# A change to a kernel

A Trainium2 kernel in raw Bass. Each change is traced through the code before it is run; then its result is given, and at the end why.

## The inputs

From the reference program:

~~~python
D_MODEL = 2048
BATCH = 1
SEQ = 256
DEPTH = 1
MEM_LEN = 256
MEM_HEADS = 4
MEM_HEAD_DIM = D_MODEL // MEM_HEADS
SC_W = D_MODEL // 4
SC_K = 3
RW_HEAD_DIM = 64
RW_W = D_MODEL // 4
RW_HEADS = RW_W // RW_HEAD_DIM
RW_LORA_W = 96
RW_LORA_A = 96
RW_LORA_G = 256
RW_DECAY_SCALE = math.exp(-0.5)
RW_LN_EPS = 64e-5
RET_HEADS = 4
RET_DK = 128
RET_DV = 2 * RET_DK
RET_CHUNK = 128
RET_LN_EPS = 1e-5
NSA_HEADS = 8
NSA_KV_HEADS = 2
NSA_DH = 64
NSA_GROUP = NSA_HEADS // NSA_KV_HEADS
CMP_LEN = 32
CMP_STRIDE = 16
CMP_HIDDEN = 256
SEL_BLOCK = 64
SEL_TOP = 16
WINDOW = 512
Q_BLOCK = 128
FFN_DIM = 5632
FFN_K = 3
ROPE_THETA = 10000.0
EPS = 1e-6
N_BRANCH = 4
SC_SIZES = (SC_W, SC_W, SC_W)
RW_SIZES = (RW_W, RW_W, RW_W, RW_LORA_W, RW_LORA_A, RW_LORA_G)
RET_SIZES = (RET_HEADS * RET_DK, RET_HEADS * RET_DK, RET_HEADS * RET_DV, RET_HEADS * RET_DV)
NSA_SIZES = (NSA_HEADS * NSA_DH,) + (NSA_KV_HEADS * NSA_DH,) * 6 + (NSA_HEADS * 3,)
GATE_SIZES = (D_MODEL,) * N_BRANCH
~~~

The reference program's inputs, by name, type and shape:

~~~text
x: float32 [1, 256, 2048]
mem: float32 [1, 256, 2048]
positions: int32 [1, 256]
ln_mix_pre: float32 [1, 2048]
ln_mix_post: float32 [1, 2048]
ln_mem_q: float32 [1, 2048]
ln_mem_kv: float32 [1, 2048]
ln_mem_post: float32 [1, 2048]
ln_ffn_pre: float32 [1, 2048]
ln_ffn_post: float32 [1, 2048]
w_in: float32 [1, 2048, 16088]
sc_conv: float32 [1, 3, 512]
rw_mu: float32 [1, 1984]
rw_w0: float32 [1, 512]
rw_w2: float32 [1, 96, 512]
rw_a0: float32 [1, 512]
rw_a2: float32 [1, 96, 512]
rw_g2: float32 [1, 256, 512]
rw_k_k: float32 [1, 512]
rw_k_a: float32 [1, 512]
rw_r_k: float32 [1, 8, 64]
rw_lnx_g: float32 [1, 512]
rw_lnx_b: float32 [1, 512]
nsa_cmp_pos: float32 [1, 2, 32, 64]
nsa_cmp_w1: float32 [1, 2, 2048, 256]
nsa_cmp_w2: float32 [1, 2, 256, 64]
w_branch: float32 [1, 2560, 2048]
w_out: float32 [1, 2048, 2048]
mem_wq: float32 [1, 2048, 2048]
mem_wkv: float32 [1, 2048, 4096]
mem_wo: float32 [1, 2048, 2048]
ffn_w_up: float32 [1, 2048, 11264]
ffn_conv_w: float32 [1, 3, 11264]
ffn_conv_b: float32 [1, 11264]
ffn_w_down: float32 [1, 5632, 2048]
~~~

## The kernel

This version passes the check below. Parts that the changes do not touch are left out, as marked.

~~~python
import math
from contextlib import ExitStack
import numpy as np
import concourse.bass as bass
from concourse import mybir
D = 2048
T = 256
P = 128
KT = D // P
MEM_HEADS, MEM_DH = 4, 512
RW_TILES, RW_CH = 4, 64
NCH = T // RW_CH
# ... lines 13 to 67 left out
    at, out = {}, 0
    for k, v in cols.items():
        at[k] = (out, v.shape[1])
# ... lines 71 to 76 left out
VEC_AT = {}
# ... lines 78 to 81 left out
MIX = ([("rw", i) for i in (4, 5, 6, 7, 0, 1, 2, 3, 8, 9, 10, 11)] + [("zw", 0), ("za", 0), ("rw", 12), ("rw", 13)]
# ... lines 83 to 87 left out
AT = {}
for _n, _c in enumerate(MIX):
    AT[_c] = _n
def token_pair(n):
# ... lines 92 to 97 stand in the diff
M_WOUT = M_LOOP + 6 * (KT - G0_TILES)
# ... lines 99 to 112 left out
def program(nc, A, const_dram, decay_dram, const_at, out):
    f32, i32 = mybir.dt.float32, mybir.dt.int32
    ALU, ACT, AX = mybir.AluOpType, mybir.ActivationFunctionType, mybir.AxisListType
    MUL, ADD, SUB, MAX, MIN = ALU.mult, ALU.add, ALU.subtract, ALU.max, ALU.min
    ctx = ExitStack()
    with ctx:
        def sb(name, shape, dt=f32):
            return ctx.enter_context(nc.sbuf_tensor(name, shape, dt))
        sems = {}
        def sem(name):
            if name not in sems:
                sems[name] = ctx.enter_context(nc.semaphore(name))
            return sems[name]
# ... lines 126 to 130 left out
        rstd = sb("rstd", [P, T])
        small = sb("small", [P, 400])
# ... lines 133 to 140 left out
        raw = part(0, 2, 2, 8, P)
        wsplit = [partr(8192, 2, 8, P), partr(10240, 2, 8, P), partr(4096, 2, 8, P), partr(6144, 2, 8, P)]
        H = partr(12288, KT, 2 * T)
# ... lines 144 to 147 left out
        def cc(name):
            a, n = const_at[name]
            return cst[:, a:a + n]
        def vv(name, i=0, n=1, rows=P):
            a, _ = VEC_AT[name]
            return vec[0:rows, a + i:a + i + n]
# ... lines 154 to 156 left out
        bank = ctx.enter_context(nc.psum_tensor("bank", [P, 2, 512], f32))
        big = bank[:, :, 0:T]
        sm = ctx.enter_context(nc.psum_tensor("sm", [P, 6, 512], f32))
        A0 = 22272
        xT, sq0 = slab(8208, 4096, T), slab(12304, 4096, T)
        kmul = slab(17424, 1024).rearrange("p (a b t) -> p a b t", a=2, b=2)
        ones = slab(22288, 128)
        posf, posi = slab(23056, 256), part(A0 + 23312, T, dt=i32)
        zp = slab(0, 4112, 257)
# ... lines 166 to 171 left out
        scb = slab(19472, 1536).rearrange("p (b s t) -> p b s t", b=2, t=T)
        sct = slab(21008, 256)
        kvr = slab(21264, 1536, T)
        qn = slab(23056, 1024, T)
# ... lines 176 to 199 left out
        gtok = small[:, 32:80].rearrange("p (s c) -> p s c", s=2)
        hidK = small[:, 80:140].rearrange("p (k c) -> p k c", k=2)
        kc0, kcr, krt = small[:, 140:170], small[:, 170:200], small[:, 200:230]
# ... lines 203 to 209 stand in the diff
        pcT = scr[0:64, :].rearrange("p (q t) -> p q t", q=4)
        pu = slab(19472, 768)
        pT = slab(20240, 768)
        rqk = slab(2048, 2048, T)
        rv = slab(12304, 2048).rearrange("p (s c) -> p s c", s=2)
        rg = slab(0, 2048, T)
# ... lines 216 to 220 left out
        g0 = slab(23056, 1024 * G0_TILES).rearrange("p (k j t) -> p k j t", k=G0_TILES, t=T)
# ... lines 222 to 224 left out
        gts = part(28416, 2, 4, T)
        res = part(16384, KT, T)
# ... lines 227 to 240 left out
        yT = part(45328, KT, T)
# ... lines 242 to 244 left out
        def bc(ap, n):
            return ap.unsqueeze(1).to_broadcast([ap.shape[0], n, ap.shape[1]])
        def bl(ap, n):
            return ap.unsqueeze(2).to_broadcast([ap.shape[0], ap.shape[1], n])
# ... lines 249 to 251 left out
            return (sem("half_used"), 2 * (M_DOWN + 11 * quad + 10) + 2) if n else (sem("y_mm"), quad + 1)
# ... lines 253 to 259 stand in the diff
                cols = w.shape[1]
# ... lines 261 to 270 stand in the diff
                        load(base + j, sources[j](i), lambda k, v: i * (k * per) + v)
            for n, (what, i) in enumerate(MIX):
                if n == AT[("rv", 2)]:
                    sp.wait_ge(sem("rw_y_mm"), NCH)
                    sp.dma_start(decay.rearrange("p h c -> p (h c)"), decay_dram).then_inc(sem("decay_loaded"), 16)
# ... lines 276 to 282 stand in the diff
                    sp.dma_start(lora[:, 2:4, :], A["lora_g"]).then_inc(sem("lora_loaded"), 16)
                    sp.dma_start(arena[:, 27152:27536], A["w_cmp2"]).then_inc(sem("lora_loaded"), 16)
# ... lines 285 to 292 left out
            for j in range(KT):
                load(M_WOUT + j, A["w_out"][j], one)
                if j == 1:
                    sp.wait_ge(sem("half_used"), 2 * (M_WOUT - 3) + 2)
                    sp.dma_start(memn, A["memT"]).then_inc(sem("mem_loaded"), 16)
                if j == 3:
                    sp.wait_ge(sem("merged"), KT)
                    sp.dma_start(res, A["xT"]).then_inc(sem("x_loaded0"), 16)
# ... lines 301 to 305 left out
            for j in range(8, 11 * QUADS):
                if j == 8:
                    sp.wait_ge(sem("res_T"), 8)
# ... lines 309 to 315 left out
        def _(pe):
            outd, half_used, lo_done = sem("chunk_out"), sem("half_used"), sem("lo_done")
# ... lines 318 to 336 left out
            def mix_half(n, h):
                what = MIX[n][0]
                if h == 0 and n >= 2:
                    pe.wait_ge(outd, n - 1)
# ... lines 341 to 343 left out
                if h == 0 and what == "cmp":
                    pe.wait_ge(sem("blk_low"), MIX[n][1] // 2 + 1)
                b = bank[:, n % 2, :]
                w = wsplit[(2 * n + h) % 4]
                pe.wait_ge(sem("hi_done"), 2 * n + h + 1)
                for term in ("high", "low") if h == 0 else ("low", "high"):
                    if term == "low":
                        pe.wait_ge(lo_done, 2 * n + h + 1)
                    for k in range(8):
# ... lines 353 to 357 left out
                        else:
                            dst, x = (b[:, 30:60], blk2[:, 0, c:c + 30]) if what == "cmp" \
                                else (b[:, T:2 * T], H[:, 8 * h + k, 0:T])
# ... lines 361 to 372 stand in the diff
                return mm
            at_half = [4]
            def go(n, h=0):
                while at_half[0] < 2 * n + h:
                    mix_half(*divmod(at_half[0], 2))
                    at_half[0] += 1
# ... lines 379 to 396 left out
                                             M1=M1, M2=M2, L2=L2, Vc=Zv).items()}
# ... lines 398 to 403 stand in the diff
                                   cc("ident")[96:120, 96:120], start=True, stop=True)
# ... lines 405 to 461 left out
            def four(base, off, fn):
                rows = [slice(64 * h, 64 * h + 64) for h in range(2)]
# ... lines 464 to 500 left out
            def rw_var():
                pe.wait_ge(sem("rw_ysq"), 1)
                for j in range(2):
# ... lines 504 to 517 stand in the diff
                mm.then_inc(sem("nsa_rope_mm"), 1)
# ... lines 519 to 545 left out
            def nsa_rot_kc():
# ... lines 547 to 553 stand in the diff
                    mm = pe.matmul(sm[:, 4 + j, :], cc("rot64"), qn[:, 2 * j:2 * j + 2, :], start=True, stop=True)
# ... lines 555 to 588 left out
            def unit_pv(u):
# ... lines 590 to 606 left out
                                   skip_group_check=True)
# ... lines 608 to 613 stand in the diff
            def ret_scores():
# ... lines 615 to 628 left out
            def ret_sum(src, need, val, name):
                pe.wait_ge(sem(need), val)
                for h in range(4):
                    for j in range(2):
# ... lines 633 to 640 stand in the diff
                first_high(1, q)
                if q == 1:
                    first_low(0, 0).then_inc(half_used, 1)
# ... lines 644 to 652 stand in the diff
            rw_g()
# ... lines 654 to 747 left out
            prod_out = sem("prod_out")
            one = lambda k, v: v
            def high_products(m, h, at, x, k0, n, dst, start, stop=False):
                pe.wait_ge(sem("hi_done"), at(2, 2 * m + h + 1))
# ... lines 752 to 921 left out
                    mm.then_inc(sem("norm_mm"), 1)
# ... lines 923 to 972 left out
        def _(act):
            outd = sem("chunk_out")
            act.sem_inc(sem("prod_out"), 2)
            act.dma_start(vec[:, :], A["vec"]).then_inc(sem("gains_loaded"), 16)
            cp, idt = ACT.Copy, ACT.Identity
            def std(k):
                act.wait_ge(sem("norm_mm"), k)
                act.activation(rstd[:, :], sm[:, 5, 0:T], ACT.Sqrt, bias=small[:, 391:392], scale=1.0 / D) \
# ... lines 981 to 990 stand in the diff
                act.wait_ge(half_loaded[2 * (m % 2) + h], at(8, 16 * (m // 2 + 1)))
                if m >= 2:
                    act.wait_ge(half_used, at(2, 2 * m + h - 3))
# ... lines 994 to 1011 stand in the diff
                if what == "rv" and i % 2 == 0:
# ... lines 1013 to 1015 left out
                if what == "cmp":
# ... lines 1017 to 1023 stand in the diff
                    k, z = divmod(at_half[0], 2)
                    at_half[0] += 1
                    if z == 0:
                        if k:
                            high(k + 1, 1, one, width(k + 1, 1))
                        if token_pair(k):
                            mix_cross(k - 1)
                    else:
                        high(k + 2, 0, one, width(k + 2, 0))
                        if not token_pair(k + 1):
                            mix_cross(k)
# ... lines 1035 to 1042 left out
            def rw_kk_norm():
                act.wait_ge(sem("rw_kk_mm"), 1)
# ... lines 1045 to 1051 stand in the diff
            def rw_zg():
# ... lines 1053 to 1063 left out
            def rw_exps():
                act.wait_ge(sem("rw_cum"), 3)
                act.activation(dW, cs, ACT.Exp, scale=-RW_DECAY)
                act.activation(sig, sig, ACT.Exp, scale=-RW_DECAY).then_inc(sem("rw_exps"), 1)
                act.wait_ge(sem("rw_exps"), 1)
                act.activation(cs, cs, ACT.Exp, scale=RW_DECAY).then_inc(sem("rw_exps"), 1)
            def rw_gout():
                act.wait_ge(sem("rw_g_mm"), 1)
                act.activation(gl, sm[:, 0:2, :].rearrange("p b t -> p (b t)"), cp).then_inc(sem("rw_g_out"), 1)
# ... lines 1073 to 1144 left out
            def unit_pT(u):
# ... lines 1146 to 1149 left out
                act.activation(pT[:, 512:768], sm[:, 3, 0:256], cp).then_inc(sem("nsa_pT"), 1)
                if u % 2 == 0 and u:
                    unit_o(u // 2 - 1)
            def unit_o(q):
                act.wait_ge(sem("nsa_pv_mm"), 2 * q + 2)
                act.activation(obr_nsa[:, q, :], sm[:, 4 + q % 2, 0:T], cp).then_inc(sem("nsa_o"), 1)
            def obr_high(src, n, x, name, need):
                act.wait_ge(sem(name), need)
                act.activation(X2[:, x:x + n, 0:T], src, cp).then_inc(sem("obr_high"), 1)
# ... lines 1159 to 1162 left out
            def ret_sq():
                act.wait_ge(sem("ret_vector"), 2)
                act.activation(osq, oc, ACT.Square).then_inc(sem("ret_scalar"), 1)
            def ret_std():
# ... lines 1167 to 1182 stand in the diff
            go(17)
# ... lines 1184 to 1254 left out
            def cross_out(m, at, b):
                act.wait_ge(half_used, at(2, 2 * m + 2))
                act.activation(cross[:, b, :], bank[:, b, T:2 * T], cp).then_inc(sem("cross_out"), 1)
            def branch_cross(m, at, x):
                act.wait_ge(half_used, at(2, 2 * m + 2))
                act.activation(bcross[:, x], sm[:, 2 * x:2 * x + 2, T:2 * T], cp).then_inc(sem("branch_cross"), 1)
# ... lines 1261 to 1273 left out
            def merge(i, tiles):
                at = lambda k, v: i * (12 * k) + v
                for t in range(tiles):
                    for j in range(6):
                        m = M_LOOP + 6 * t + j
                        high(m + 2, 0, at)
                        if j < 4:
# ... lines 1281 to 1287 stand in the diff
                            merged_high(3)
                        high(m + 2, 1, at)
# ... lines 1290 to 1314 left out
            for j in range(KT):
# ... lines 1316 to 1318 left out
                elif 4 <= j < 12 and j % 2 == 0:
                    q = j // 2 - 2
                    act.wait_ge(sem("res_ready"), q + 1)
                    act.activation(yT[:, 4 * q:4 * q + 4, :], res[:, 4 * q:4 * q + 4, :], ACT.Square) \
                       .then_inc(sem("res_sq"), 1)
# ... lines 1324 to 1330 stand in the diff
                with act.Fori(0, count) as i:
# ... lines 1332 to 1341 left out
            def turned(h):
                act.wait_ge(sem("ma_T_mm"), h + 1)
                act.activation(pmT[:, h % 2].rearrange("p s t -> p (s t)"), sm[:, 2, :], cp).then_inc(sem("ma_pT"), 1)
# ... lines 1345 to 1348 left out
            for j in range(0, KT, 2):
# ... lines 1350 to 1353 left out
                act.activation(cross[:, 0, :], bank[:, 0, T:2 * T], cp).then_inc(sem("cross_out"), 1)
# ... lines 1355 to 1378 left out
            act.wait_ge(sem("norm_mm"), 5)
            act.activation(root5, sm[:, 5, 0:T], ACT.Sqrt, bias=small[:, 391:392], scale=1.0 / D) \
               .then_inc(sem("norm_std"), 1)
# ... lines 1382 to 1414 left out
                        act.activation(rstd[:, :], rstd[:, :], ACT.Sqrt).then_inc(sem("norm_std"), 1)
# ... lines 1416 to 1468 left out
        def _(pool):
# ... lines 1470 to 1474 left out
            pool.memset(small[:, 391:392], EPS).then_inc(sem("eps_set"), 1)
            pool.memset(ones, 1.0).then_inc(sem("eps_set"), 1)
            pool.memset(kcx, 0.0).then_inc(sem("zeroed"), 1)
            pool.memset(zp[:, :, 0:1], 0.0).then_inc(sem("zeroed"), 1)
            pool.memset(seg, 1.0).then_inc(sem("zeroed"), 1)
            pool.wait_ge(sem("zeroed"), 3)
# ... lines 1481 to 1487 stand in the diff
            pool.wait_ge(sem("rw_kk"), 1)
# ... lines 1489 to 1499 left out
            pool.memset(kx, 0.0).then_inc(sem("zeroed"), 1)
# ... lines 1501 to 1507 stand in the diff
                link(pool.tensor_tensor(x[:, 1:], x[:, 1:], t[:, :T - 1], ADD))
# ... lines 1509 to 1519 left out
            pool.tensor_copy(hidV[:, :, :, 1, :].rearrange("p k g c -> p (k g) c"),
# ... lines 1521 to 1527 stand in the diff
                for q in range(1, 4):
                    pool.wait_ge(sem(need), first + q)
                    ins = pool.tensor_tensor(x[:, 0:4, :], x[:, 0:4, :], x[:, 4 * q:4 * q + 4, :], ADD)
# ... lines 1531 to 1534 left out
            def y_tile(step, i, n, value, tile):
                squares, sums = y_base[step]
                pool.wait_ge(sem("prod_out"), value)
# ... lines 1538 to 1548 left out
            pool.wait_ge(sem("prod_out"), M_WO - R_OFF)
# ... lines 1550 to 1569 left out
        def _(dve):
# ... lines 1571 to 1575 left out
            def mark(ins, name, n):
                ins.then_inc(sem(name), 1)
                dve.wait_ge(sem(name), n)
            stt, tt, ts = dve.scalar_tensor_tensor, dve.tensor_tensor, dve.tensor_scalar
            def inv_std(k):
                dve.wait_ge(sem("norm_std"), k)
                link(dve.reciprocal(rstd[:, :], rstd[:, :]))
            def scaled_quarter(dst, src, q, name, done, n):
                for k in range(4 * q, 4 * q + 4):
                    mm = stt(dst[:, k, :], src[:, k, :], vv(name, k), rstd[:, :], MUL, MUL)
# ... lines 1586 to 1592 stand in the diff
                return (((4, 4), (8, 4))[m % 2])[h] if M_BR <= m < M_LOOP else 8
            def token_shift(m):
                a, b, rows, _ = SHIFTS[m]
# ... lines 1596 to 1599 left out
            def evict(n):
                dve.wait_ge(sem("mix_cross"), n + 1)
                what, i = MIX[n]
                rows, s, c = P, bank[:, n % 2, 0:T], cross[:, n % 2, :]
                if what == "rw":
                    d = zp[:, i if i < 12 else i + 2, 1:257]
                elif what == "zw":
                    d, rows = zp[:, 12, 1:257], 96
                elif what == "za":
                    d, rows = zp[:, 13, 1:257], 120
# ... lines 1610 to 1615 left out
                elif what == "cmp":
                    kv, ht = divmod(i, 2)
# ... lines 1618 to 1634 left out
                elif what == "rg":
                    if i == 0:
                        dve.wait_ge(sem("nsa_cmpT_mm"), 1)
# ... lines 1638 to 1644 stand in the diff
                    k, z = divmod(at_half[0], 2)
                    at_half[0] += 1
                    if z == 0:
                        if k:
                            low(k + 1, 1, one, width(k + 1, 1))
                        if token_pair(k):
                            evict(k - 1)
                    else:
# ... lines 1653 to 1711 stand in the diff
            go(10)
            link(reciprocals(bonus, 3))
            go(10, 1)
            mark(tt(kk, kk, bonus, MUL), "rw_cum", 1)
# ... lines 1716 to 1721 stand in the diff
            ts(trig[:, 0], bc(posf[:, :], 2), cc("inv_ret"), None, MUL)
            go(11, 1)
            link(ts(trig[:, 1], bc(posf[:, :], 2), cc("inv_nsa"), None, MUL))
# ... lines 1725 to 1738 stand in the diff
            go(15)
            link(stt(tf, kf, -TWO_PI[1], tf, MUL, ADD))
# ... lines 1741 to 1746 stand in the diff
            dve.wait_ge(sem("gate_mm"), 1)
# ... lines 1748 to 1758 left out
            mark(stt(Zk, tmp, 1.0, Zk, ADD, MUL), "rw_cum", 4)
            go(18, 1)
# ... lines 1761 to 1766 stand in the diff
                mm = stt(s4(Zr)[:, i, :], s4(Zr)[:, i, :], vv("rw_r_k", i), s4(Zk)[:, i, :], MUL, MUL)
            mark(mm, "rw_ready", 1)
# ... lines 1769 to 1784 left out
            stt(g16(M1), quarter[:, :, 1, :], -1.0, bc(cc("incl"), 16), MUL, MUL)
            mark(dve.tensor_copy(g16(Nm), quarter[:, :, 0, :]), "rw_s_out", 1)
# ... lines 1787 to 1792 stand in the diff
            mark(masked(M2, quarter[:, :, 1, :], "incl"), "rw_s_out", 2)
# ... lines 1794 to 1798 left out
            mark(tt(g16(Zm), bc(cc("eye64"), 16), g16(Zm), SUB), "rw_x_ready", 1)
# ... lines 1800 to 1805 stand in the diff
            def level2(n):
# ... lines 1807 to 1812 left out
            def nsa_blocks(kv):
                dve.wait_ge(sem("nsa_dup_mm"), 1)
                src = sm[:, 4 + kv, :].rearrange("p (g c l o) -> p g c l o", g=2, l=8, o=2)
# ... lines 1816 to 1824 left out
            def blk_low(kv):
                dve.wait_ge(sem("blk_high"), kv + 1)
                tt(blk2[:, 1, 480 * kv:480 * kv + 480], blk[:, kv].rearrange("p i g c -> p (i g c)"),
                   blk2[:, 0, 480 * kv:480 * kv + 480].bitcast(f32), SUB).then_inc(sem("blk_low"), 1)
# ... lines 1829 to 1870 left out
            def cmp_arg():
                dve.wait_ge(sem("nsa_cmps_mm"), 1)
                src = sm[:, 4, 0:240].rearrange("p (q s h c) -> p q s h c", q=4, s=2, h=2)
# ... lines 1874 to 1919 left out
            go(27, 1)
# ... lines 1921 to 1930 stand in the diff
            level2(4)
# ... lines 1932 to 1938 left out
# ... lines 1939 to 1944 stand in the diff
# ... lines 1945 to 1964 left out
# ... lines 1965 to 1970 stand in the diff
# ... lines 1971 to 1986 left out
# ... lines 1987 to 1993 stand in the diff
# ... lines 1994 to 1996 left out
            link(tt(rt2, sm[:, 0:4, :].rearrange("p b (i t) -> p (b i) t", t=T), bc(trig[:, 0, 1, :], 8), MUL))
            go(60, 1)
# ... lines 1999 to 2004 stand in the diff
# ... lines 2005 to 2009 left out
            for j in range(2):
# ... lines 2011 to 2016 stand in the diff
# ... lines 2017 to 2033 left out
# ... lines 2034 to 2044 stand in the diff
                tt(X2[:, s, T:2 * T], sm[:, 3:5, :].rearrange("p b (k t) -> p (b k) t", t=T),
                   X2[:, s, 0:T].bitcast(f32), SUB).then_inc(sem("ma_o"), 1)
            def add_cross(dst, number, b):
                dve.wait_ge(sem("cross_out"), number)
                tt(dst, bank[:, b:b + 1, 0:T], cross[:, b:b + 1, :], ADD).then_inc(sem("prod_out"), 1)
# ... lines 2050 to 2060 left out
            def low_quarter(dst, src, q, need, first, done):
                s = slice(4 * q, 4 * q + 4)
                dve.wait_ge(sem(need), first + q)
                tt(dst[:, s, T:2 * T], src[:, s, :], dst[:, s, 0:T].bitcast(f32), SUB).then_inc(sem(done), 1)
# ... lines 2065 to 2078 left out
            def merge(i, tiles):
# ... lines 2080 to 2085 left out
                for t in range(tiles):
                    for j in range(6):
                        m = M_LOOP + 6 * t + j
# ... lines 2089 to 2094 stand in the diff
                            branch(j - 4, i * 4 + (2 * G0_TILES + 2 * t + j - 4 + 1), gts[:, t], lstep)
# ... lines 2096 to 2141 left out
            for j in range(0, KT, 2):
# ... lines 2143 to 2146 left out
                low(m + 3, 0, one)
# ... lines 2148 to 2154 stand in the diff
                with dve.Fori(0, 4) as i:
# ... lines 2156 to 2175 left out
            for j in range(KT):
                position(M_WO + j, one, yT[:, j:j + 1, :])
                if j == KT - 1:
                    dve.wait_ge(sem("prod_out"), M_WO + j - R_OFF + 1)
# ... lines 2180 to 2192 left out
            dve.wait_ge(sem("norm_std"), 5)
# ... lines 2194 to 2207 left out
            def ffn_group(i, first, head):
# ... lines 2209 to 2211 left out
                def scaled(m, s):
                    dve.wait_ge(sem("prod_out"), at(1, m - R_OFF + 1))
                    tt(rawu[:, s, :], rawu[:, s, :], rstd[:, :], MUL).then_inc(sem("ffn_scaled"), 1)
# ... lines 2215 to 2232 left out
                        dve.wait_ge(sem("norm_mm"), 6)
                        mark(stt(rstd[:, :], sm[:, 5, 0:T], 1.0 / D, eps5, MUL, ADD), "norm_var", 1)
                        dve.wait_ge(sem("norm_std"), 6)
# ... lines 2236 to 2299 left out
def layout(x):
    z = lambda n: np.zeros(n, np.float32)
    w_in = x["w_in"][0]
    RW, RET, NSA, GATE = 1536, 3520, 6592, 7896
# ... lines 2304 to 2307 left out
    a["w_rw"] = np.concatenate([tiles(w_in[:, RW:RW + 1536]), tiles(w_in[:, RW + 1728:RW + 1984])])
    za = np.concatenate([w_in[:, RW + 1632:RW + 1728], w_in[:, NSA + 1280:NSA + 1304], np.zeros((D, 8), np.float32)], 1)
    a["w_zwa"] = np.concatenate([tiles(w_in[:, RW + 1536:RW + 1664]), tiles(za)])
    sc = tiles(w_in[:, :1536])
# ... lines 2312 to 2316 left out
    rv = tiles(w_in[:, RET + 1024:RET + 2048], 2 * P)
# ... lines 2318 to 2347 left out
def kernel(**inputs):
# ... lines 2349 to 2355 left out
    A = {k: nc.dram_tensor("in_" + k, v.shape, mybir.dt.from_np(v.dtype), kind="ExternalInput").ap()
# ... lines 2357 to 2362 left out
~~~

## The check

Each version is built for the chip and then run in the instruction-level simulator with its race detector on. The run must end, and the outputs must be finite and agree with the reference within bounds. A version can fail by a data race, a semaphore race, a deadlock, NaN or inf, wrong values, a read of memory that it has not written, or a refusal by the build. The simulator fills memory that was never written with NaN and refuses most reads of bytes that still belong to an earlier tile.

## Change 1, to the kernel above

~~~diff
--- before.py
+++ after.py
@@ -92,6 +92,11 @@
     return n < NMIX and MIX[n][0] == "rv" and MIX[n][1] % 2 == 1
 SHIFTS = ((4, 8, P, ("rw", 7)), (0, 4, P, ("rw", 3)), (8, 12, P, ("rw", 11)), (12, 14, 96, ("za", 0)),
           (14, 16, P, ("rw", 13)))
+SCALED = [("shift", 0), ("shift", 1), ("shift", 2), ("shift", 3), ("shift", 4), ("sc", 0), ("sc", 1), ("sc", 2), ("sc", 3),
+          ("kv", 0), ("kv", 1), ("q", 0), ("rq", 0), ("rk", 0), ("rg", 0), ("rg", 1), ("g0", 0), ("g0", 1), ("g0", 2)]
+SCALED = {key: n + 1 for n, key in enumerate(SCALED)}
+def split_at(m, h):
+    return 2 * m + h + 1 if m >= 2 else 2 * h + m + 1
 M_BR = NMIX
 M_LOOP = M_BR + 2 * G0_TILES
 PAIRS = (KT - G0_TILES) // 2
@@ -203,7 +208,7 @@
         kcx = small[:, 230:290].rearrange("p (g h c) -> p g h c", g=2, h=2)
         cmx, csum = small[:, 290:306], small[:, 306:322]
         umax, unb, usum, uscl = [small[:, 338 + 4 * i:342 + 4 * i] for i in range(4)]
-        ysum, ymean, root5c = small[:, 360:368].rearrange("p (s q) -> p s q", s=2), small[:, 368:370], small[:, 370:372]
+        ysum, ymean, root5c, rcol = small[:, 360:368].rearrange("p (s q) -> p s q", s=2), small[:, 368:370], small[:, 370:372], small[:, 376:378]
         mmax, mnb, msum = [small[:, 354 + 2 * i:356 + 2 * i] for i in range(3)]
         esc = slab(0, 240, 15)
         pcs = slab(256, 512, 32)
@@ -253,7 +258,7 @@
         block = ctx.enter_context(nc.Block())
         @block.sync
         def _(sp):
-            for q in range(4):
+            def load_x(q):
                 sp.dma_start(xT[:, 4 * q:4 * q + 4, :], A["xT"][:, 4 * q:4 * q + 4, :]).then_inc(sem(f"x_loaded{q}"), 16)
             hl, split = [sem(f"half_loaded{i}") for i in range(4)], sem("lo_done")
             def load(m, w, at):
@@ -261,10 +266,20 @@
                 first = cols // 2 if cols == 8 * P else 8 * P
                 for h in range(2):
                     if m >= 2:
-                        sp.wait_ge(split, at(2, 2 * m + h - 3))
+                        sp.wait_ge(split, at(2, split_at(m - 2, h)))
                     a, z = (0, first) if h == 0 else (first, cols)
                     sp.dma_start(raw[:, m % 2, h, 0:(z - a) // P, :].rearrange("p k c -> p (k c)"), w[:, a:z])                       .then_inc(hl[2 * (m % 2) + h], 16)
+            def load_half(m, h, w):
+                sp.dma_start(raw[:, m, h].rearrange("p k c -> p (k c)"), w[:, 8 * P * h:8 * P * (h + 1)]).then_inc(hl[2 * m + h], 16)
             one = lambda k, v: v
+            load_x(0)
+            load_half(0, 0, A["w_rw"][MIX[0][1]])
+            load_half(1, 0, A["w_rw"][MIX[1][1]])
+            load_x(1)
+            load_x(2)
+            load_half(0, 1, A["w_rw"][MIX[0][1]])
+            load_half(1, 1, A["w_rw"][MIX[1][1]])
+            load_x(3)
             def loop(base, count, per, sources):
                 with sp.Fori(0, count) as i:
                     for j in range(per):
@@ -276,7 +291,8 @@
                 src = {"rw": "w_rw", "zw": "w_zwa", "za": "w_zwa", "sc": "w_sc", "kv": "w_kv", "cmp": "w_cmp1",
                        "q": "w_nq", "rq": "w_rq", "rk": "w_rk", "rv": "w_rv", "rg": "w_rg", "g0": f"w_g{i % 4}"}[what]
                 j = {"zw": 0, "za": 1, "g0": i // 4}.get(what, i)
-                load(n, A[src][j], one)
+                if n >= 2:
+                    load(n, A[src][j], one)
                 if n == 6:
                     sp.dma_start(posi[:, :], A["positions"].to_broadcast([P, T])).then_inc(sem("pos_loaded"), 16)
                     sp.dma_start(lora[0:96, 0:2, :], A["lora_wa"]).then_inc(sem("lora_loaded"), 16)
@@ -361,12 +377,12 @@
                             mm = pe.matmul(dst, w[:, 1, k, :], x, start=False, stop=False, skip_group_check=True)
                 mm.then_inc(half_used, 1)
             def first_high(n, q):
-                pe.wait_ge(sem("hi_done"), 2 * n + q // 2 + 1)
+                pe.wait_ge(sem("hi_done"), split_at(n, q // 2))
                 w = wsplit[2 * n + q // 2]
                 for k in range(4 * q, 4 * q + 4):
                     pe.matmul(bank[:, n, :], w[:, 0, k % 8, :], H[:, k, :], start=k == 0, stop=False, skip_group_check=True)
             def first_low(n, h):
-                pe.wait_ge(lo_done, 2 * n + h + 1)
+                pe.wait_ge(lo_done, split_at(n, h))
                 for k in range(8 * h, 8 * h + 8):
                     mm = pe.matmul(bank[:, n, T:2 * T], wsplit[2 * n + h][:, 1, k % 8, :], H[:, k, 0:T], start=False,
                                    stop=h == 1 and k == 15, skip_group_check=True)
@@ -398,6 +414,7 @@
             eye = lambda r: cst[r, const_at["ident"][0] + r.start:const_at["ident"][0] + r.stop]
             def rw_lora():
                 pe.wait_ge(sem("lora_loaded"), 16 * 3)
+                pe.wait_ge(sem("rstd_ready"), 2)
                 pe.wait_ge(sem("rw_lora_in"), 2)
                 for s in range(2):
                     mm = pe.matmul(sm[:, 5, 256 + s * 24:256 + s * 24 + 24], gsig[96:120, s * P:(s + 1) * P],
@@ -504,14 +521,14 @@
                     mm = pe.matmul(sm[:, 2 + j, :], cc("ones64"), Xm[:, j * 512:(j + 1) * 512], start=True, stop=True)
                 mm.then_inc(sem("rw_norm_mm"), 1)
             def nsa_dup():
-                pe.wait_ge(outd, AT[("kv", 1)] + 1)
+                pe.wait_ge(sem("scaled"), SCALED["kv", 0])
                 for kv in range(2):
                     for g in range(2):
                         mm = pe.matmul(sm[:, 4 + kv, g * T:(g + 1) * T], cc(f"dup{g}"), kvr[:, kv, :],
                                        start=True, stop=True)
                 mm.then_inc(sem("nsa_dup_mm"), 1)
             def nsa_rot_k():
-                pe.wait_ge(outd, AT[("kv", 5)] + 1)
+                pe.wait_ge(sem("scaled"), SCALED["kv", 1])
                 pe.wait_ge(sem("nsa_blk"), 2)
                 pe.matmul(sm[:, 4, 0:T], cc("rot64"), kvr[:, 2, :], start=True, stop=True)
                 mm = pe.matmul(sm[:, 4, T:2 * T], cc("rot64"), kvr[:, 4, :], start=True, stop=True)
@@ -547,7 +564,7 @@
                 pe.wait_ge(sem("nsa_ready"), 2)
                 pe.matmul(sm[:, 4, 64:94], cc("rot64"), kc0, start=True, stop=True).then_inc(sem("nsa_rope_mm"), 1)
             def nsa_rot_q():
-                pe.wait_ge(outd, AT[("q", 3)] + 1)
+                pe.wait_ge(sem("scaled"), SCALED["q", 0])
                 pe.wait_ge(sem("nsa_ready"), 3)
                 pe.wait_ge(sem("nsa_vcx"), 1)
                 for j in range(2):
@@ -608,6 +625,7 @@
                 mm.then_inc(sem("nsa_pv_mm"), 1)
             def ret_rot():
                 pe.wait_ge(sem("nsa_o"), 4)
+                pe.wait_ge(sem("scaled"), SCALED["rk", 0])
                 for j in range(4):
                     mm = pe.matmul(sm[:, j, :], cc("rot128"), rqk[:, 2 * j:2 * j + 2, :], start=True, stop=True)
                 mm.then_inc(sem("ret_mm"), 1)
@@ -633,8 +651,6 @@
                         mm = pe.matmul(sm[:, 4 + h // 2, h % 2 * T:h % 2 * T + T], cc("ones128"), src[:, 2 * h + j, :],
                                        start=j == 0, stop=j == 1)
                 mm.then_inc(sem(name), 1)
-            pe.wait_ge(sem("x_sum"), 1)
-            pe.matmul(sm[:, 5, 0:T], ones, sq0[:, 0, :], start=True, stop=True).then_inc(sem("norm_mm"), 1)
             for q in range(4):
                 pe.wait_ge(sem("hsplit_low"), q + 1)
                 first_high(0, q)
@@ -644,9 +660,18 @@
             first_low(0, 1).then_inc(half_used, 1)
             first_low(1, 0).then_inc(half_used, 1)
             first_low(1, 1).then_inc(half_used, 1)
-            go(7)
+            go(2, 1)
+            pe.wait_ge(sem("x_sum"), 1)
+            pe.matmul(sm[:, 5, 0:T], ones, sq0[:, 0, :], start=True, stop=True).then_inc(sem("norm_mm"), 1)
+            go(7, 1)
             pe.wait_ge(sem("consts_loaded"), 16)
             rw_kk()
+            go(10)
+            pe.wait_ge(sem("rstd_ready"), 1)
+            for t in range(2):
+                mm = pe.matmul(sm[:, 5, t * P:t * P + 64], rstd[:, t * P:(t + 1) * P], cc("ident")[:, 0:64],
+                               start=True, stop=True)
+            mm.then_inc(sem("rstd_turned"), 1)
             go(16)
             rw_lora()
             go(18)
@@ -981,10 +1006,7 @@
                    .then_inc(sem("norm_std"), 1)
             act.wait_ge(sem("eps_set"), 1)
             act.activation(small[:, 392:393], small[:, 391:392], ACT.Sqrt)
-            for q in range(4):
-                act.wait_ge(sem(f"x_loaded{q}"), 16)
-                act.activation(sq0[:, 4 * q:4 * q + 4, :], xT[:, 4 * q:4 * q + 4, :], ACT.Square) \
-                   .then_inc(sem("x_sq"), 1)
+            act.wait_ge(sem("gains_loaded"), 16)
             half_loaded, half_used = [sem(f"half_loaded{i}") for i in range(4)], sem("half_used")
             one = lambda k, v: v
             def high(m, h, at, n=8):
@@ -994,18 +1016,21 @@
                 act.activation(wsplit[(2 * m + h) % 4][:, 0, 0:n, :], raw[:, m % 2, h, 0:n, :], cp)                    .then_inc(sem("hi_done"), 1)
             def width(m, h):
                 return (((4, 4), (8, 4))[m % 2])[h] if M_BR <= m < M_LOOP else 8
+            def x_high(q):
+                act.wait_ge(sem(f"x_loaded{q}"), 16)
+                for k in range(4 * q, 4 * q + 4):
+                    act.activation(H[:, k, 0:T], xT[:, k, :], cp, scale=vv("ln_mix_pre", k)).then_inc(sem("hsplit_high"), 1)
+            x_high(0)
             high(0, 0, one)
-            std(1)
-            def x_high(q):
-                act.wait_ge(sem("h_ready"), q + 1)
-                act.activation(H[:, 4 * q:4 * q + 4, 0:T], xT[:, 4 * q:4 * q + 4, :], cp).then_inc(sem("hsplit_high"), 1)
-            high(0, 1, one)
-            x_high(0)
             high(1, 0, one)
             x_high(1)
+            x_high(2)
+            high(0, 1, one)
             high(1, 1, one)
-            x_high(2)
             x_high(3)
+            for q in range(4):
+                act.activation(sq0[:, 4 * q:4 * q + 4, :], xT[:, 4 * q:4 * q + 4, :], ACT.Square) \
+                   .then_inc(sem("x_sq"), 1)
             act.dma_start(cst[:, :], const_dram).then_inc(sem("consts_loaded"), 16)
             def mix_cross(n):
                 what, i = MIX[n]
@@ -1017,7 +1042,10 @@
                     s, d = bank[:, n % 2, 30:60], cross[:, n % 2, 0:30]
                 else:
                     s, d = bank[:, n % 2, T:2 * T], cross[:, n % 2, :]
-                act.activation(d, s, cp).then_inc(sem("mix_cross"), 1)
+                if what == "rv":
+                    act.activation(d, s, cp, scale=rcol[:, i % 2:i % 2 + 1]).then_inc(sem("mix_cross"), 1)
+                else:
+                    act.activation(d, s, cp).then_inc(sem("mix_cross"), 1)
             at_half = [0]
             def go(n, h=0):
                 while at_half[0] < 2 * n + h:
@@ -1045,7 +1073,7 @@
                 act.activation(bonus, sm[:, 2:4, :].rearrange("p b t -> p (b t)"), ACT.Sqrt) \
                    .then_inc(sem("rw_kk"), 1)
             def rw_lora_in():
-                act.wait_ge(outd, AT[("za", 0)] + 1)
+                act.wait_ge(sem("scaled"), SCALED["shift", 3])
                 act.activation(gsig[96:120, :], zp[96:120, 13, 1:257], ACT.Sigmoid).then_inc(sem("rw_lora_in"), 1)
                 act.wait_ge(sem("rw_mixed"), 4)
                 act.activation(Z[0:96, 12, :], Z[0:96, 12, :], ACT.Tanh).then_inc(sem("rw_lora_in"), 1)
@@ -1167,16 +1195,19 @@
                 act.wait_ge(sem("ret_vector"), 3)
                 act.activation(rstd4, rstd4, ACT.Sqrt).then_inc(sem("ret_scalar"), 1)
             def rg_silu():
-                act.wait_ge(outd, AT[("rg", 7)] + 1)
+                act.wait_ge(sem("scaled"), SCALED["rg", 1])
                 act.activation(rg, rg, ACT.Silu).then_inc(sem("rg_silu"), 1)
             def g0_gates(t):
-                act.wait_ge(outd, AT[("g0", 4 * t + 3)] + 1)
+                act.wait_ge(sem("scaled"), SCALED["g0", t])
                 act.activation(g0[:, t], g0[:, t], ACT.Sigmoid).then_inc(sem("g0_gates"), 1)
-            go(5, 1)
+            go(2, 1)
+            std(1)
+            go(6)
             rw_kk()
-            go(7, 1)
+            go(8)
             rw_kk_norm()
             go(15)
+            act.wait_ge(sem("rstd_ready"), 2)
             rw_lora_in()
             go(16)
             rw_sigmoids()
@@ -1281,7 +1312,7 @@
                             cross_out(m, at, j % 2)
                         else:
                             if j == 4:
-                                act.wait_ge(sem("prod_out"), i * 8 + (2 + 4 * t + 4))
+                                act.wait_ge(sem("gates_scaled"), i * 2 + (t + 1))
                                 act.activation(gts[:, t], gts[:, t], ACT.Sigmoid).then_inc(sem("gates"), 1)
                             branch_cross(m, at, j - 4)
                         if tiles == 1 and j == 5:
@@ -1324,7 +1355,7 @@
                 elif j == 15:
                     std(4)
             def query_high(q):
-                act.wait_ge(sem("h_ready"), 4 + q + 1)
+                act.wait_ge(sem("h_ready"), q + 1)
                 act.activation(X1[:, 4 * q:4 * q + 4, 0:T], yT[:, 4 * q:4 * q + 4, :], cp) \
                    .then_inc(sem("stream_high"), 1)
             def loop(base, count):
@@ -1481,7 +1512,7 @@
             pool.memset(g16(seg)[:, :, 0:1], 0.0).then_inc(sem("zeroed"), 1)
             def difference(m):
                 a, b, rows, last = SHIFTS[m]
-                pool.wait_ge(sem("chunk_out"), AT[last] + 1)
+                pool.wait_ge(sem("scaled"), SCALED["shift", m])
                 pool.tensor_tensor(Z[0:rows, a:b, :], zp[0:rows, a:b, 0:256], zp[0:rows, a:b, 1:257], SUB) \
                     .then_inc(sem("rw_diff"), 1)
             difference(0)
@@ -1501,7 +1532,7 @@
             def short_conv(i):
                 b, c, x, t = [scb[:, i % 2, s, :] for s in range(3)] + [sct]
                 w = [vv("sc_conv", 4 * j + i) for j in range(3)]
-                pool.wait_ge(sem("chunk_out"), AT[("sc", 3 * i + 2)] + 1)
+                pool.wait_ge(sem("scaled"), SCALED["sc", i])
                 link(pool.tensor_tensor(c, c, x, MUL))
                 link(pool.tensor_scalar(x, c, w[2], None, MUL))
                 link(pool.tensor_scalar(t, c, w[1], None, MUL))
@@ -1521,7 +1552,7 @@
                              hidV[:, :, :, 0, :].rearrange("p k g c -> p (k g) c")).then_inc(sem("nsa_hidV"), 1)
             pool.wait_ge(sem("rw_x_ready"), 6)
             pool.memset(pcs, 0.0).then_inc(sem("pcs_zeroed"), 1)
-            pool.wait_ge(sem("chunk_out"), AT[("rk", 3)] + 1)
+            pool.wait_ge(sem("scaled"), SCALED["rk", 0])
             pool.wait_ge(sem("rw_yc"), 3)
             pool.tensor_tensor(rt1, rqk, bc(trig[:, 0, 0, :], 8), MUL).then_inc(sem("ret_cos"), 1)
             def sum_quarters(x, need, first, done):
@@ -1586,7 +1617,7 @@
                 mark(mm, done, n)
             one = lambda k, v: v
             def low(m, h, at, n=8):
-                dve.wait_ge(sem("hi_done"), at(2, 2 * m + h + 1))
+                dve.wait_ge(sem("hi_done"), at(2, split_at(m, h)))
                 w = wsplit[(2 * m + h) % 4]
                 tt(w[:, 1, 0:n, :], raw[:, m % 2, h, 0:n, :], w[:, 0, 0:n, :].bitcast(f32), SUB).then_inc(sem("lo_done"), 1)
             def width(m, h):
@@ -1638,7 +1669,10 @@
                     d = rg[:, i, :]
                 else:
                     d = g0[:, i // 4, i % 4, :]
-                tt(d[0:rows], s[0:rows], c[0:rows], ADD).then_inc(sem("chunk_out"), 1)
+                if what == "rv":
+                    stt(d, s, rcol[:, i % 2:i % 2 + 1], c, MUL, ADD).then_inc(sem("chunk_out"), 1)
+                else:
+                    tt(d[0:rows], s[0:rows], c[0:rows], ADD).then_inc(sem("chunk_out"), 1)
             at_half = [0]
             def go(n, h=0):
                 while at_half[0] < 2 * n + h:
@@ -1653,59 +1687,59 @@
                         low(k + 2, 0, one, width(k + 2, 0))
                         if not token_pair(k + 1):
                             evict(k)
-            def gained(q):
-                dve.wait_ge(sem("x_sq"), q + 1)
-                tt(xT[:, 4 * q:4 * q + 4, :], xT[:, 4 * q:4 * q + 4, :], bl(vv("ln_mix_pre", 4 * q, 4), T), MUL) \
-                    .then_inc(sem("x_gained"), 1)
             def added(q):
                 dve.wait_ge(sem("x_sq"), q + 1)
                 link(tt(sq0[:, 0:4, :], sq0[:, 0:4, :], sq0[:, 4 * q:4 * q + 4, :], ADD))
-            def normed(q):
-                s = slice(4 * q, 4 * q + 4)
-                if q < 2:
-                    dve.wait_ge(sem("x_gained"), q + 1)
-                    tt(xT[:, s, :], xT[:, s, :], bc(rstd[:, :], 4), MUL).then_inc(sem("h_ready"), 1)
+            def x_low(q):
+                for k in range(4 * q, 4 * q + 4):
+                    dve.wait_ge(sem("hsplit_high"), k + 1)
+                    mm = stt(H[:, k, T:2 * T], xT[:, k, :], vv("ln_mix_pre", k), H[:, k, 0:T].bitcast(f32), MUL, SUB)
+                mm.then_inc(sem("hsplit_low"), 1)
+            def scaled(key, last, x, n):
+                dve.wait_ge(sem("chunk_out"), AT[last] + 1)
+                tt(x, x, bc(rstd[0:x.shape[0], :], n), MUL).then_inc(sem("scaled"), 1)
+            def scaled_shift(m):
+                a, b, _, last = SHIFTS[m]
+                if m == 3:
+                    dve.wait_ge(sem("chunk_out"), AT[last] + 1)
+                    tt(zp[0:96, 12, 1:257], zp[0:96, 12, 1:257], rstd[0:96, :], MUL)
+                    tt(zp[0:120, 13, 1:257], zp[0:120, 13, 1:257], rstd[0:120, :], MUL).then_inc(sem("scaled"), 1)
                 else:
-                    scaled_quarter(xT, xT, q, "ln_mix_pre", "h_ready", q + 1)
-            def x_low(q):
-                s = slice(4 * q, 4 * q + 4)
-                dve.wait_ge(sem("hsplit_high"), q + 1)
-                tt(H[:, s, T:2 * T], xT[:, s, :], H[:, s, 0:T].bitcast(f32), SUB).then_inc(sem("hsplit_low"), 1)
+                    scaled("shift", last, zp[:, a:b, 1:257], b - a)
             dve.wait_ge(sem("gains_loaded"), 16)
-            gained(0)
-            added(1)
-            gained(1)
-            added(2)
-            added(3)
+            x_low(0)
+            low(0, 0, one)
+            low(1, 0, one)
+            x_low(1)
+            x_low(2)
+            low(0, 1, one)
+            low(1, 1, one)
+            x_low(3)
+            go(2)
+            for q in range(1, 4):
+                added(q)
             link(tt(sq0[:, 0:2, :], sq0[:, 0:2, :], sq0[:, 2:4, :], ADD))
             dve.wait_ge(sem("eps_set"), 2)
             mark(tt(sq0[:, 0:1, :], sq0[:, 0:1, :], sq0[:, 1:2, :], ADD), "x_sum", 1)
-            low(0, 0, one)
-            inv_std(1)
-            normed(0)
-            normed(1)
-            x_low(0)
-            normed(2)
-            x_low(1)
-            low(0, 1, one)
-            normed(3)
-            x_low(2)
-            x_low(3)
-            low(1, 0, one)
-            low(1, 1, one)
-            go(4, 1)
+            go(3, 1)
+            dve.wait_ge(sem("norm_std"), 1)
+            mark(dve.reciprocal(rstd[:, :], rstd[:, :]), "rstd_ready", 1)
+            go(4)
+            scaled_shift(0)
+            go(5)
             token_shift(0)
             def reciprocals(x, i, n=1):
                 for k in range(i, i + n):
                     mm = dve.reciprocal(x[:, k * T:(k + 1) * T], x[:, k * T:(k + 1) * T])
                 return mm
             go(8)
+            scaled_shift(1)
+            go(8, 1)
             dve.wait_ge(sem("rw_kk"), 2)
             link(ts(bonus, bonus, 1e-12, None, MAX))
             reciprocals(bonus, 0)
-            go(8, 1)
+            go(9)
             token_shift(1)
-            go(9)
             reciprocals(bonus, 1)
             go(9, 1)
             reciprocals(bonus, 2)
@@ -1716,6 +1750,8 @@
             tf = trig[:, :, :, :].rearrange("p a b t -> p (a b t)")
             kf = kmul.rearrange("p a b t -> p (a b t)")
             go(11)
+            dve.wait_ge(sem("rstd_turned"), 1)
+            dve.tensor_copy(rcol, sm[:, 5, 0:2 * P].rearrange("p (s t) -> p s t", s=2)[:, :, 0]).then_inc(sem("rstd_ready"), 1)
             dve.wait_ge(sem("pos_loaded"), 16)
             dve.wait_ge(sem("consts_loaded"), 16)
             link(dve.tensor_copy(posf[:, :], posi[:, :]))
@@ -1725,14 +1761,15 @@
             go(12)
             ts(kmul[:, :, 0], trig[:, :, 0], 1 / (2 * math.pi), 0.25, MUL, ADD)
             link(ts(kmul[:, :, 1], trig[:, :, 1], 1 / (2 * math.pi), None, MUL))
-            go(12, 1)
+            scaled_shift(2)
+            go(13)
             token_shift(2)
-            go(13)
             link(ts(kmul, kmul, MAGIC, None, ADD))
             go(13, 1)
             link(ts(kmul, kmul, MAGIC, None, SUB))
             link(ts(kmul[:, :, 0], kmul[:, :, 0], 0.25, None, SUB))
             go(14)
+            scaled_shift(3)
             link(stt(tf, kf, -TWO_PI[0], tf, MUL, ADD))
             go(14, 1)
             token_shift(3)
@@ -1741,6 +1778,7 @@
             go(15, 1)
             link(stt(tf, kf, -TWO_PI[2], tf, MUL, ADD))
             go(16)
+            scaled_shift(4)
             mark(ts(tf, tf, 3.1415925, -3.1415925, MIN, MAX), "trig_arg", 1)
             go(16, 1)
             token_shift(4)
@@ -1761,6 +1799,7 @@
             dve.wait_ge(sem("rw_exps"), 2)
             tt(QR[:, :, 0, :], g16(kk), g16(sig), MUL)
             go(19)
+            scaled("sc", ("sc", 2), scb[:, 0], 3)
             link(tt(QR[:, :, 1, :], g16(Zr), g16(dW), MUL))
             go(19, 1)
             for i in range(4):
@@ -1787,6 +1826,7 @@
             go(22, 1)
             link(masked(P1, g16(Nm), "up0"))
             tt(g16(Xm), bc(cc("eye64"), 16), g16(P1), SUB)
+            scaled("sc", ("sc", 5), scb[:, 1], 3)
             go(23)
             dve.wait_ge(sem("rw_s_mm"), 2)
             masked(L2, quarter[:, :, 0, :], "strict")
@@ -1800,6 +1840,7 @@
             go(25)
             dve.wait_ge(sem("rw_s_mm"), 6)
             ts(g16(Bt), wide(0), -1.0, None, MUL).then_inc(sem("rw_s4_out"), 1)
+            scaled("sc", ("sc", 8), scb[:, 0], 3)
             def level(n):
                 dve.wait_ge(sem("rw_p1_mm"), n)
                 masked(P1, wide(0), f"up{n}").then_inc(sem("rw_p1_out"), 1)
@@ -1921,10 +1962,13 @@
             level(2)
             go(28)
             level2(2)
+            scaled("sc", ("sc", 11), scb[:, 1], 3)
             go(29)
             level(3)
             go(29, 1)
             level2(3)
+            go(30)
+            scaled("kv", ("kv", 1), kvr[:, 0:2, :], 2)
             go(30, 1)
             level(4)
             go(31)
@@ -1939,6 +1983,7 @@
             blk_low(0)
             nsa_blocks(1)
             go(34)
+            scaled("kv", ("kv", 5), kvr[:, 2:6, :], 4)
             u_out(0)
             blk_low(1)
             go(34, 1)
@@ -1965,6 +2010,7 @@
             dve.wait_ge(sem("rw_norm_mm"), 2)
             mark(ts(Nm, flat2(2), 1.0 / 64, 64e-5, MUL, ADD), "rw_yc", 2)
             go(42)
+            scaled("q", ("q", 3), qn, 4)
             dve.wait_ge(sem("rw_std"), 1)
             reciprocals(Nm, 0)
             go(42, 1)
@@ -1987,7 +2033,12 @@
             cmp_p()
             mark(tt(obr_rw, s4(Yc), s4(gl), MUL), "rw_yc", 3)
             dve.sem_inc(sem("branches"), 1)
+            go(46)
+            scaled("rq", ("rq", 3), rqk[:, 0:4, :], 4)
             for u in range(8):
+                if u == 3:
+                    go(50)
+                    scaled("rk", ("rk", 3), rqk[:, 4:8, :], 4)
                 go(46 + 3 * u // 2, u % 2)
                 unit_max(u)
                 go(46 + (3 * u + 1) // 2, 1 - u % 2)
@@ -1999,6 +2050,7 @@
             dve.wait_ge(sem("ret_cos"), 1)
             mark(tt(rqk, rt1, rt2, ADD), "ret_vector", 1)
             go(62)
+            scaled("rg", ("rg", 3), rg[:, 0:4, :], 4)
             dve.wait_ge(sem("ret_mm"), 2)
             dve.wait_ge(sem("decay_loaded"), 16)
             for h in range(4):
@@ -2011,6 +2063,7 @@
                 mm = stt(o2[:, :, j, :], four, -1.0 / 256, o2[:, :, j, :], MUL, ADD)
             mark(mm, "ret_vector", 2)
             go(66)
+            scaled("rg", ("rg", 7), rg[:, 4:8, :], 4)
             dve.wait_ge(sem("ret_mm"), 5)
             mark(ts(rstd4, four, 1.0 / 256, 1e-5, MUL, ADD), "ret_vector", 3)
             obr_low(obr_sc, 4, 8, 1)
@@ -2034,11 +2087,16 @@
             mark(tt(oc, oc, rg, MUL), "ret_vector", 4)
             go(69, 1)
             obr_low(obr_nsa, 4, 16, 3)
+            go(70)
+            scaled("g0", ("g0", 3), g0[:, 0], 4)
             go(70, 1)
             obr_low(oc, 8, 0, 4)
             dve.wait_ge(sem("nsa_o"), 4)
             dve.sem_inc(sem("branches"), 2)
+            go(74)
+            scaled("g0", ("g0", 7), g0[:, 1], 4)
             go(NMIX)
+            scaled("g0", ("g0", 11), g0[:, 2], 4)
             def ma_low(h):
                 s = slice(4 * h, 4 * h + 4)
                 dve.wait_ge(sem("ma_o_high"), h + 1)
@@ -2089,6 +2147,9 @@
                         low(m + 2, 0, at)
                         if j < 4:
                             add_cross(gts[:, t, j:j + 1, :], i * 8 + (4 * t + j + 1), j % 2)
+                            if j == 3:
+                                dve.wait_ge(sem("prod_out"), i * 8 + (2 + 4 * t + 4))
+                                tt(gts[:, t], gts[:, t], bc(rstd[:, :], 4), MUL).then_inc(sem("gates_scaled"), 1)
                         else:
                             if j == 4:
                                 dve.wait_ge(sem("gates"), i * 2 + (t + 1))
@@ -2148,7 +2209,7 @@
                 add_cross(memV[:, 1:2, j * P:(j + 2) * P], m - R_OFF, 1)
                 low(m + 3, 1, one)
                 if j in (0, 4, 8, 12):
-                    scaled_quarter(yT, res, j // 4, "ln_mem_q", "h_ready", 4 + j // 4 + 1)
+                    scaled_quarter(yT, res, j // 4, "ln_mem_q", "h_ready", j // 4 + 1)
                 else:
                     low_quarter(X1, yT, j // 4, "stream_high", 9, "stream_split")
             def loop(base, dst):
~~~

### Trace

1. The diff in order.
- `SCALED`, `split_at`: a numbering for semaphore `scaled`, and a new order for the first four weight halves.
- `rcol = small[:, 376:378]`.
- sync: x quarters and the four halves are interleaved; `load` waits on `split_at(m - 2, h)`; n < 2 is skipped in the MIX loop.
- PE: `first_high`/`first_low` use `split_at`; `rw_lora` waits `rstd_ready` 2; `nsa_dup`, `nsa_rot_k`, `nsa_rot_q` and `ret_rot` wait `scaled`; the norm matmul moves after `go(2, 1)`; a matmul turns `rstd` into `sm` bank 5.
- ACT: `x_high` applies the gain and counts `hsplit_high` 16 times; squares come later; `mix_cross` scales rv; `std(1)` moves; gate and silu waits change; `gates_scaled`; `query_high` counts from 1.
- Pool: `difference`, `short_conv` and the retention rope wait `scaled`.
- DVE: `low` uses `split_at`; `x_low` becomes a fused op; `scaled` calls; rv evict uses `rcol`; gates are scaled in `merge`; `h_ready` renumbered.

2. Do the first four halves agree on order? ACT issues `high` (0,0), (1,0), (0,1), (1,1), so `hi_done` 1 to 4. `split_at` gives 0+0+1=1, 0+1+1=2, 2+0+1=3, 2+1+1=4. DVE issues `low` in the same order. Sync load m=2 waits `lo_done` 1 then 3, m=3 waits 2 then 4, and m=4,h=0 waits `split_at(2,0)`=5, the old value 2·4−3. So each raw slot is freed by its own reader. PE still counts `half_used` as (0,0), (0,1), (1,0), (1,1), and the `high` wait 2m+h−3 (1, 2, 3, 4 for m=2, 3) matches the `wsplit` slots. Consistent.

3. Is H ready for PE? `x_high(q)` increments once per k after the `x_loaded` wait; `x_low` waits k+1 and increments `hsplit_low` once per q on its last op; PE waits q+1. At q=3 that is `hsplit_high` 16 and `hsplit_low` 4. The `stt` gives x·gain − high, matching ACT's scaled copy. The [P,1] gain is legal on both engines; both wait `gains_loaded`.

4. Start-up cycle? PE `go(2, 1)` runs only half (2,0), needing `chunk_out` 1 and `hi_done`/`lo_done` 5. ACT `go(2, 1)` issues `high(2,0)`, cross 0, `high(2,1)`, `high(3,0)`, cross 1, `high(3,1)`; its largest `half_used` need is 4, from `first_low(1,1)`. DVE `go(2)` issues low (2,0), (2,1), (3,0) and evicts 0, 1, then waits `x_sq` and gives `x_sum`. PE then gives `norm_mm`, ACT `norm_std`, and DVE after `go(3, 1)` reads it. `go(3, 1)` needs `high(4,1)`, which ACT issues in `go(6)` after `std(1)`. No cycle.

5. Does early eviction overwrite `sq0` or `xT`? Evicts 0 to 2 write `zp`, 0 to 4112 in the slab; `xT` is 8208 to 12304 and `sq0` 12304 to 16400. Disjoint. Where `Z` lies is left out, but `difference(0)` follows `scaled` 1, which follows `x_sum`.

6. The rw_kk stretch. PE `go(7, 1)` ends at half (7,0), then `rw_kk`. ACT `go(6)` reaches `high(7,0)`, which needs `half_used` 11. DVE reaches `token_shift(0)` after `go(5)`, whose shift 0 needs `AT[("rw",7)]+1`=4, issued by `go(4)`. ACT `go(8)` needs `half_used` 15 for `high(9,0)` and, through cross 7, PE half (7,1), which comes after PE `rw_kk`. ACT's own `rw_kk` precedes `go(8)`, so its input is available. DVE `go(8, 1)` needs `high(9,1)` after `rw_kk_norm`, which waits PE's `rw_kk`, not DVE's later work. The `rw_kk` bodies are partly left out; the printed waits close.

7. Is `rcol` right and ready? PE waits `rstd_ready` 1, after DVE's reciprocal, so bank 5 has already been read by `std(1)`. out[i,j] = sum over p of rstd[p,tP+i]·ident[p,j] = rstd[j,tP+i]; column 0 of each 128 stride is one value per token. Both 64-column outputs fit one bank. DVE waits `rstd_turned` before copying and increments `rstd_ready` to 2; `rw_lora` waits 2 before writing bank 5 again, and ACT waits 2 before any rv cross. DVE's reads follow many linked operations. The printed ranges of `small` stop at 372 and resume at 391, so 376:378 is unclaimed there.

8. Does `scaled` count in `SCALED` order? DVE issues shifts 0 to 4, sc at go(19), go(22,1), go(25), go(28), kv at 30 and 34, q 42, rq 46, rk 50, rg 62 and 66, g0 70, 74 and the end: 19 events in table order. Each waits `AT[last]+1`: 4, 8, 12, 14, 16, and by those go points later 19, 22 and so on, already evicted by the same queue. For shift 3 two ops write rows 0:96 and 0:120, with the increment on the second. ACT reads zp[96:120,13] after it.

9. Could the new `go(50)` at u=3 block? The next line is `go(46 + 9 // 2, 1)`=`go(50, 1)` anyway, before `unit_max(3)`. Nothing moves past a unit.

10. Is anything left unscaled, or scaled twice? rw, zw, za, sc, kv, q, rq, rk, rg and g0 have calls; rv has s·rcol + c with c already scaled; cmp derives from scaled kv; loop gates are handled in `merge`. rv parity as token half rests on `token_pair` and `s=2`; its evict destination is left out.

11. Loop gates. At j=3 DVE waits `i*8+(2+4t+4)`, ACT's former wait, multiplies, and gives `gates_scaled`. ACT at j=4 waits `i*2+(t+1)`; for the single-tile tail with i=6 that is 13, after 12 from the pairs. `rstd` must survive until then; the printed later `std` calls, such as `std(4)`, come after the merges.

12. `h_ready`: the four early increments went with `normed`, and `query_high` and `scaled_quarter` both use q+1. No printed line waits above 4.

13. The riskiest new access is ACT's and DVE's reading of `rcol` for rv; it is closed by `act.wait_ge(sem("rstd_ready"), 2)` and, on DVE, by the linked operations that follow the copy. No fault was found in the printed lines, so the forecast is a pass, with a small remainder for aliases and waits left out.

Verdict before the run: it passes the check (chance of passing: 82 in 100).

### Result

The version passed the check. It also gave the right result on a Trainium2 chip.

## Why change 1 passed

A near version failed with a data race:

~~~text
RaceCondition: Single-core race (core 0)
WRITE(part1_49) without proper synchronization with prior op READ(part1_49) which is DVE instruction #15, but this WRITE is only synchronized with DVE instructions through #6. The current op is SDMA packets on HWDGE queue of SP (qSPDynamicHW) engines 0,1,2,3,4,5,6,7,8,9,10,11,12,13,14,15 (#9 on engine 0).
Prior Instruction I-13882 : DVE TensorTensor wait:S[hi_done]>=2 out=[dt.float32r@part3_51_set+1024:[[2048, 128], [1, 1024]]] in=[dt.float32@part1_49_set+1024:[[4096, 128], [1, 1024]], dt.float32@part3_51_set:[[2048, 128], [1, 1024]]] op=AluOpType.subtract  update:S[lo_done]++1
[cut]
~~~

From that version to this one:

~~~diff
--- before.py
+++ after.py
@@ -96,4 +96,6 @@
           ("kv", 0), ("kv", 1), ("q", 0), ("rq", 0), ("rk", 0), ("rg", 0), ("rg", 1), ("g0", 0), ("g0", 1), ("g0", 2)]
 SCALED = {key: n + 1 for n, key in enumerate(SCALED)}
+def split_at(m, h):
+    return 2 * m + h + 1 if m >= 2 else 2 * h + m + 1
 M_BR = NMIX
 M_LOOP = M_BR + 2 * G0_TILES
@@ -265,5 +267,5 @@
                 for h in range(2):
                     if m >= 2:
-                        sp.wait_ge(split, at(2, 2 * m + h - 3))
+                        sp.wait_ge(split, at(2, split_at(m - 2, h)))
                     a, z = (0, first) if h == 0 else (first, cols)
                     sp.dma_start(raw[:, m % 2, h, 0:(z - a) // P, :].rearrange("p k c -> p (k c)"), w[:, a:z])                       .then_inc(hl[2 * (m % 2) + h], 16)
@@ -376,10 +378,10 @@
                 mm.then_inc(half_used, 1)
             def first_high(n, q):
-                pe.wait_ge(sem("hi_done"), 2 * n + q // 2 + 1)
+                pe.wait_ge(sem("hi_done"), split_at(n, q // 2))
                 w = wsplit[2 * n + q // 2]
                 for k in range(4 * q, 4 * q + 4):
                     pe.matmul(bank[:, n, :], w[:, 0, k % 8, :], H[:, k, :], start=k == 0, stop=False, skip_group_check=True)
             def first_low(n, h):
-                pe.wait_ge(lo_done, 2 * n + h + 1)
+                pe.wait_ge(lo_done, split_at(n, h))
                 for k in range(8 * h, 8 * h + 8):
                     mm = pe.matmul(bank[:, n, T:2 * T], wsplit[2 * n + h][:, 1, k % 8, :], H[:, k, 0:T], start=False,
@@ -1616,5 +1618,5 @@
             one = lambda k, v: v
             def low(m, h, at, n=8):
-                dve.wait_ge(sem("hi_done"), at(2, 2 * m + h + 1))
+                dve.wait_ge(sem("hi_done"), at(2, split_at(m, h)))
                 w = wsplit[(2 * m + h) % 4]
                 tt(w[:, 1, 0:n, :], raw[:, m % 2, h, 0:n, :], w[:, 0, 0:n, :].bitcast(f32), SUB).then_inc(sem("lo_done"), 1)
~~~

The easiest place to break was the reuse of `raw`. The change makes ACT and DVE split the first four halves in the order (0,0), (1,0), (0,1), (1,1), while later tiles keep the old order. A count on `lo_done` therefore identifies a half only through its place in that order.

`split_at` gives those halves 1, 2, 3, 4, so `sp.wait_ge(split, at(2, split_at(m - 2, h)))` holds the load of m=2, h=1 until `lo_done` 3, the increment of `low(0, 1)`.

The near version waited `2 * m + h - 3`, which is 2. `low(0, 0)` and `low(1, 0)` already supply that. The DVE queue runs four `x_low(0)` ops, those two lows, eight more `x_low` ops, then `low(0, 1)`. Counted from one, the lows are #5, #6 and #15, matching the message: the write is synchronized only through #6, and the prior read is #15. The printed `hi_done` wait of 2 and the +1024 offset fit `low(0, 1)`, since the old formula gives 0+1+1. The write is the load of m=2, h=1: of the loads on the SP queue it is the one that refills `raw[:, 0, 1]` and whose old wait is 2, the count that `low(1, 0)`, #6, supplies.

The rule comes from the code and the message: a slot may be refilled only once the refill is synchronized through its own reader. For m of 2 or more, `split_at` equals the old formula.

The trace in hindsight. The forecast was right. Step 2 decided it: it recounted `split_at` as 1 to 4 and found loads m=2 waiting 1 then 3 and m=3 waiting 2 then 4, so "each raw slot is freed by its own reader". The near version's race is on exactly that slot.



Step 13 named `rcol` as the riskiest access; the printed part of the near version's message reports a fault only on `raw`, and says nothing about `rcol`. Step 6 rested partly on left-out `rw_kk` bodies, step 7 on unprinted ranges of `small`, step 10 on the left-out rv destination, and step 11 on left-out code between the first norm and the merges for the life of `rstd`. The pass settles those doubts for the simulator's check, and the reported chip run gave the right result as well.

To carry over. When a change reorders the first producers behind a counting semaphore, recompute every wait on that count, including the DMA load that refills the slot, and check that the awaited number covers that slot's own last reader.
